# A change to a kernel

A Trainium2 kernel in raw Bass. Each change is traced through the code before it is run; then its result is given, and at the end why.

## The inputs

From the reference program:

~~~python
D_MODEL = 1024
BATCH = 1
SEQ = 128
DEPTH = 2
DEC_BATCH = 1
DEC_SEQ = 512
PAST_LEN = 128
GRID_W = 64
HEAD_DIM = 64
N_HEADS = 8
N_KV_HEADS = 2
ATTN_WIDTH = N_HEADS * HEAD_DIM
KV_WIDTH = N_KV_HEADS * HEAD_DIM
POOL_WIDTH = D_MODEL - ATTN_WIDTH
POOL_WINDOWS = (2, 4, 8, 16)
N_POOL_GROUPS = 4
POOL_GROUP_DIM = POOL_WIDTH // N_POOL_GROUPS
IN_WIDTH = ATTN_WIDTH + 2 * KV_WIDTH + POOL_WIDTH
D_FF = 2816
CONV_WIDTH = 3
Q_BLOCK = 128
ROPE_THETA = 10000.0
EPS = 1e-6
N_MOD = 6
kernel_name = 'hybrid_attn_pool_diffusion_trunk'
_drawn_inputs = setup_inputs
def setup_inputs(seed: int = 0) -> dict:
    key = jax.random.key(seed)
    ks = jax.random.split(key, 24)
    nrm = jax.random.normal
    f32 = jnp.float32
    d = D_MODEL
    return {
        'x_prompt': nrm(ks[0], (BATCH, SEQ, d), f32),
        'x_sample': nrm(ks[1], (DEC_BATCH, DEC_SEQ, d), f32),
        'cache_k': nrm(ks[2], (DEC_BATCH, DEPTH, PAST_LEN, N_KV_HEADS, HEAD_DIM), f32),
        'cache_v': nrm(ks[3], (DEC_BATCH, DEPTH, PAST_LEN, N_KV_HEADS, HEAD_DIM), f32),
        'c': nrm(ks[4], (DEC_BATCH, d), f32),
        'c_ctx': nrm(ks[5], (d,), f32),
        'w_mod': nrm(ks[6], (DEPTH, d, N_MOD * d), f32) * (0.5 * d ** -0.5),
        'b_mod': nrm(ks[7], (DEPTH, N_MOD * d), f32) * 0.01,
        'norm1_g': 1.0 + 0.05 * nrm(ks[8], (DEPTH, d), f32),
        'w_in': nrm(ks[9], (DEPTH, d, IN_WIDTH), f32) * d ** -0.5,
        'q_norm_g': 1.0 + 0.05 * nrm(ks[10], (DEPTH, HEAD_DIM), f32),
        'k_norm_g': 1.0 + 0.05 * nrm(ks[11], (DEPTH, HEAD_DIM), f32),
        'w_pool': nrm(ks[12], (DEPTH, N_POOL_GROUPS, POOL_GROUP_DIM, POOL_GROUP_DIM), f32) * POOL_GROUP_DIM ** -0.5,
        'pool_scale': 1.0 + 0.05 * nrm(ks[13], (DEPTH, POOL_WIDTH), f32),
        'w_out': nrm(ks[14], (DEPTH, d, d), f32) * d ** -0.5,
        'norm2_g': 1.0 + 0.05 * nrm(ks[15], (DEPTH, d), f32),
        'w_up': nrm(ks[16], (DEPTH, d, 2 * D_FF), f32) * d ** -0.5,
        'conv_w': nrm(ks[17], (DEPTH, CONV_WIDTH, 2 * D_FF), f32) * CONV_WIDTH ** -0.5,
        'conv_b': nrm(ks[18], (DEPTH, 2 * D_FF), f32) * 0.01,
        'w_down': nrm(ks[19], (DEPTH, D_FF, d), f32) * D_FF ** -0.5,
        'final_norm_g': 1.0 + 0.05 * nrm(ks[20], (d,), f32),
    }
def setup_inputs(seed=0):
    import zlib
    import numpy as np
    out = dict(_drawn_inputs(seed))
    spreads = {}
    factors = {'cache_k': 8.0,
     'cache_v': 6.665,
     'b_mod': 3.696,
     'q_norm_g': 8.0,
     'pool_scale': 3.926,
     'conv_b': 8.0}
    for name, (base, spread) in spreads.items():
        noise = np.random.default_rng([zlib.crc32(name.encode()), seed]).standard_normal(out[name].shape)
        drawn = base * np.exp(spread * noise) if base else spread * noise
        out[name] = __import__('jax').numpy.asarray(drawn.astype(out[name].dtype))
    for name, factor in factors.items():
        out[name] = (out[name] * factor).astype(out[name].dtype)
    return out
~~~

## The kernel

This version passes the check below. Parts that the changes do not touch are left out, as marked.

~~~python
from contextlib import ExitStack
import numpy as np
import concourse.bass as bass
from concourse import mybir
F32 = mybir.dt.float32
F32R = mybir.dt.float32r
ALU = mybir.AluOpType
ACT = mybir.ActivationFunctionType
AX_X = mybir.AxisListType.X
P = 128
HALF = P // 2
QUAD = 32
# ... lines 13 to 19 left out
def shape_constants(n_prompt, n_sample, head_dim):
    ident = np.eye(P, dtype=np.float32)
# ... lines 22 to 32 left out
    for g, w in enumerate(WINDOWS):
        for s, n in enumerate((n_prompt, n_sample)):
# ... lines 35 to 37 left out
    fold = np.tile(np.eye(QUAD), (P // QUAD, P // QUAD))
    return np.concatenate([
        ident, block, ones, np.cos(angle), (np.sin(angle) * sign),
        np.broadcast_to(edges.reshape(1, -1), (P, edges.size)), fold], axis=1).astype(np.float32)
def build(nc, x_prompt, x_sample, cache_k, cache_v, c, c_ctx, w_mod, b_mod, norm1_g, w_in,
          q_norm_g, k_norm_g, w_pool, pool_scale, w_out, norm2_g, w_up, conv_w, conv_b,
          w_down, final_norm_g, consts, y_prompt, y_sample, new_k, new_v):
    DEPTH, D, IN_WIDTH = w_in.shape
# ... lines 46 to 54 left out
    FF = w_down.shape[1]
    NK = D // P
    NT = T // P
    NQ = AW // P
    NF = FF // P
    NG = 2
    FG = NF // NG
    N_MOD = 6
    SCALE = float(HD) ** -0.5
    assert TP == P and TS % P == 0 and KV == P and PAST == P and NF % NG == 0
# ... lines 65 to 82 left out
    def tile_in(L):
        return L * PER_LAYER
    def tile_out(L):
        return tile_in(L) + N_IN
# ... lines 87 to 90 left out
    OWN = [tile_in(L) + 2 for L in range(DEPTH)] + [tile_up(L, 0) + t for L in range(DEPTH) for t in range(3)]
    UNITS = []
    for b in range(1, NT):
        at = 0 if b == 1 else NH // 2
# ... lines 95 to 101 left out
    GROUP_END = {end: i for i, (end, _, _) in enumerate(GROUPS)}
    with ExitStack() as ctx:
        def sb(name, shape, dt=F32, at=ctx):
            return at.enter_context(nc.sbuf_tensor(name, shape, dt))
        def sem(name):
            return ctx.enter_context(nc.semaphore(name))
# ... lines 108 to 114 left out
        n_const = consts.shape[1]
        cst = sb("cst", [P, n_const])
        ident, head_ones, ones = (cst[:, i * P:(i + 1) * P] for i in range(3))
        cos, sin = (cst[:, 3 * P + i * TS:3 * P + (i + 1) * TS] for i in range(2))
        fold = cst[:, n_const - P:n_const]
        edge = cst[:, 3 * P + 2 * TS:n_const - P].rearrange("p (g s e c) -> p g s e c", g=NPOOL, s=2, e=2)
# ... lines 121 to 144 left out
        with ExitStack() as inputs:
            TX, ROW = T + 2, T + 16
            in_flat = [sb(name, [P, NK * ROW], F32R, at=inputs) for name in ("in_hi", "in_lo")]
            in_hi_x, in_lo_x = [t[:, :].rearrange("p (k t) -> p k t", k=NK) for t in in_flat]
            in_hi, in_lo = [t[:, 0:NK * T].rearrange("p (k t) -> p k t", k=NK) for t in in_flat]
            with ExitStack() as own:
                xin = sb("xin", [P, NT, D], at=own)
                rows = sb("rows", [P, DEPTH, 3, P], at=own)
                cond_rows = sb("cond_rows", [2 * NK, P], at=own)
                N_FIRST = 2 * (NK // 2)
# ... lines 155 to 162 left out
            with ExitStack() as own:
# ... lines 164 to 174 left out
                U_W = U_S + TS + PAD
# ... lines 176 to 190 left out
        pair = [ctx.enter_context(nc.psum_tensor(f"pair{i}", [P, 2 * 512], F32)) for i in range(4)]
        LIN0 = 512 - EDGE
        lin = [pair[i][:, LIN0:LIN0 + T] for i in range(4)]
        lin_x = [pair[i][:, LIN0:LIN0 + TX] for i in range(2)]
        HALVES_X = ((0, EDGE), (EDGE, TX))
        MODP = 832
        V_BMOD, V_CONVB, V_N1, V_N2, V_PS, V_QG, V_KG = (0, 0), (0, 48), (0, 92), (0, 100), (0, 108), (0, 112), (0, 113)
        V_TAP = ((1, 0), (1, NF * 2), (2, 0))
        V_FIN = (2, 44)
        N_ROWS = (114, 88, 52)
        assert 2 * NF == 44 and NK == 8
        def v(L, place, i, n=1):
            return vec[:, L, place[0], ds(place[1] + i, n)]
        s_const, s_rows, s_x = sem("const_loaded"), sem("rows_loaded"), [sem(f"x_loaded{b}") for b in range(5)]
        s_crow = sem("cond_rows_loaded")
        s_vec_t, s_vec = sem("vec_transposed"), sem("vec_ready")
        s_cond, s_eps = sem("cond_ready"), sem("eps_ready")
        s_xt, s_xe, s_xe_dve = sem("x_transposed"), sem("x_evacuated"), sem("x_evacuated_by_vector")
        s_c32, s_c32z = sem("cond_columns_ready"), sem("cond_columns_cleared")
        s_frow, s_fcol, s_fmod = sem("first_rows_copied"), sem("first_columns_done"), sem("first_feature_ready")
# ... lines 211 to 216 stand in the diff
        s_gain, s_mfirst = sem("gain_ready"), sem("first_used")
        s_xsq = sem("x_squares_summed")
        s_mraw = [sem(f"mod_loaded{i}") for i in range(2)]
        s_macc, s_mred, s_mod = sem("mod_accumulated"), sem("mod_reduced"), sem("mod_ready")
        s_mpart = sem("mod_part_summed")
        s_sld, s_second = [sem(f"second_loaded{i}") for i in range(2)], sem("second_used")
        s_srow, s_st = sem("second_rows_copied"), sem("second_transposed")
        s_xupd, s_sq, s_ss, s_ss0 = sem("x_updated"), sem("squares_ready"), sem("squares_summed"), sem("sum_cleared")
        s_stat, s_sd, s_rstd, s_bc = sem("stat_done"), sem("std_ready"), sem("rstd_ready"), sem("rstd_spread")
        s_nt, s_hhi, s_h = sem("normed"), sem("h_hi_ready"), sem("h_ready")
        s_lina, s_xa, s_sqa, s_ssa = sem("lin_a_done"), sem("x_a_updated"), sem("squares_a_ready"), sem("squares_a_summed")
        s_ya, s_yta, s_y7, s_yt7 = sem("y_a_gained"), sem("y_a_transposed"), sem("y_b_gained"), sem("y_b_transposed")
        s_ye7 = sem("y_b_copied")
        s_stata, s_sda, s_rstda, s_bca = sem("stat_a_done"), sem("std_a_ready"), sem("rstd_a_ready"), sem("rstd_a_spread")
        s_nta, s_hhia, s_ha = sem("normed_a"), sem("h_a_hi_ready"), sem("h_a_ready")
        s_qsq, s_qst, s_qsd, s_qrs = sem("qk_squared"), sem("qk_stat"), sem("qk_std"), sem("qk_rstd_ready")
        s_qturn = sem("query_std_transposed")
        s_nrq, s_kn, s_shuf = sem("rq_negated"), sem("key_normed"), sem("qk_shuffled")
# ... lines 235 to 246 left out
        s_first, s_const0 = [sem(f"first_loaded{i}") for i in range(N_FIRST)], sem("ident_loaded")
# ... lines 248 to 263 left out
        def o_place(G):
            _, b, pairs = GROUPS[G]
            at = ((G // 2 + (1 if b == 0 else 0)) % 2) * 512
            src = pair[3][:, at:at + len(pairs) * P].rearrange("p (t c) -> p t c", t=len(pairs))
            return src, (slice(None), slice(pairs[0], pairs[-1] + 1), slice(b * P, (b + 1) * P))
        pooled_place = [lin[2], lin[0], lin[1], lin[2]]
        def turned_place(i):
            return pair[2][:, 0:T] if i < NU - 2 else lin[i % 2]
        def rq_of(sign, i):
            b, h = UNITS[i]
            at = (h // 2 * NT + b) * 2 + h % 2
            return rq[:, sign, at:at + 1]
        def y_place(m):
            return pair[2 + m % 2][:, 0:T]
        def n_copied(b):
            return NK - 2 if b in B_TILES else NK - 1
        def y_rest(b):
            if b in Y_SCALAR:
                at = 512 if b in B_TILES else 768
                return pair[3][:, at:at + n_rest(b) * P]
            at = 512 + (Y_VECTOR.index(b) * 2 * P if b in B_TILES else 0)
            return pair[2][:, at:at + n_rest(b) * P]
        def n_rest(b):
            return NK - n_copied(b)
        def turned_x(b):
# ... lines 289 to 297 stand in the diff
        def up_result(g, j, s):
            return lin[2 + s if g == 0 and isinstance(j, int) and j == 1 else s]
        def e_of(n):
            return E_TILE.index(n) if n in E_TILE else None
        def own_place(n):
            t = n % PER_LAYER
            if t == 2:
                return w_third_in
            return w_own_up[2 * (t - N_IN - N_OUT):2 * (t - N_IN - N_OUT) + 2]
        def adds(i):
            return i * NK - i // 2
        def upd_out(L):
            return L * (1 + NG) * NK
        def upd_down(L, g):
            return upd_out(L) + (1 + g) * NK
        @block.sync
        def _(sp):
            def load_w(n, s, src, nk):
                if not isinstance(n, int) or n >= 2:
                    sp.wait_ge(s_wlo, n - 1)
                sp.dma_start(w_raw[:, s, 0:nk, :], src).then_inc(s_raw[s], 16)
            def load_mod(C, k, s):
                if C is None:
                    return
                if not isinstance(k, int) or unit(C, k) >= 2:
                    sp.wait_ge(s_macc, 2 * k + (2 * unit(C, 0) - 2))
                L, ch = C // N_MOD, C % N_MOD
                sp.dma_start(mod_raw[:, s, :], w_mod[L, ds(k * P, P), ch * D:(ch + 1) * D]).then_inc(s_mraw[s], 16)
            def load_first(f):
                if f == 4:
                    sp.wait_ge(s_mfirst, 1)
                elif f == 5:
                    sp.wait_ge(s_mfirst, 3)
                elif f == 6:
                    sp.wait_ge(s_h, 2 * NK)
                ch, at = (1, f) if f < NK // 2 else (0, f - NK // 2)
                src = w_mod[0][:, ch * D + at * 2 * P:ch * D + (at + 1) * 2 * P]
                sp.dma_start(first_place[f], src.rearrange("(i p) n -> p i n", p=P)).then_inc(s_first[f], 16)
            def load_second(k):
                if k == 0:
                    sp.wait_ge(s_xsq, NT)
                elif k > 1:
                    sp.wait_ge(s_second, k - 1)
                sp.dma_start(second_place[k % 2], w_mod[0, k * P:(k + 1) * P, 2 * D:4 * D]).then_inc(s_sld[k % 2], 16)
            def load_in(L, n):
# ... lines 343 to 364 stand in the diff
            load_first(6)
            load_first(7)
            for L in range(DEPTH):
                if L > 0:
                    sp.wait_ge(s_o, L * NU)
                sp.dma_start(past[:, 0, :], cache_k[0, L].rearrange("t h d -> t (h d)")).then_inc(s_past, 16)
                sp.dma_start(past[:, 1, :], cache_v[0, L].rearrange("t h d -> t (h d)")).then_inc(s_past, 16)
                sp.dma_start(wp[:, :, :], w_pool[L].rearrange("g c d -> c g d")).then_inc(s_wp, 16)
                for n in range(N_IN):
                    if L == 0 and 2 <= n < NK:
                        load_second(n)
                    if n + 4 < N_IN:
                        load_in(L, n + 4)
                    else:
                        load_out(L, n + 4 - N_IN)
                if L == 0:
                    sp.wait_ge(s_second, NK)
                    for s in range(2):
# ... lines 383 to 402 left out
                for g in range(NG):
                    A, B, C = mlp_chunks(L, g)
                    with sp.Fori(2, 5) as j:
# ... lines 406 to 412 left out
                    with sp.Fori(7, 10) as j:
# ... lines 414 to 432 left out
                    elif L + 1 < DEPTH:
                        for n in range(4):
                            load_in(L + 1, n)
            for i, b in enumerate(Y_VECTOR):
                sp.wait_ge(s_yn, i + 1)
                dst = y_prompt[0] if b == 0 else y_sample[0, (b - 1) * P:b * P, :]
                sp.dma_start(dst, yout[:, b, :]).then_inc(s_out, 16)
            sp.wait_ge(s_out, 16 * (NT + 2 * DEPTH))
        @block.gpsimd
        def _(pool):
# ... lines 443 to 470 left out
            for L in range(DEPTH):
                if L > 0:
                    pool.wait_ge(s_lin, tile_in(L))
                else:
# ... lines 475 to 477 left out
                    pool.wait_ge(s_vec, 2)
# ... lines 479 to 484 left out
                for g in range(NPOOL):
                    pool.wait_ge(s_u, 2 * (L * NPOOL + g + 1))
                    src, lo, hi = u[:, g, :], 0, U_W
                    for r in range(g + 1):
# ... lines 489 to 495 left out
                        pool.tensor_tensor(dst[:, lo:hi], src[:, lo - left:hi - left], src[:, lo + right:hi + right],
                                           ALU.add).then_inc(s_tstep, 1)
                        done += 1
                        src = dst
                    pool.wait_ge(s_tstep, done)
                    for s, (at, n) in enumerate(((U_P, TP), (U_S, TS))):
                        for e_, a0 in enumerate((at, at + n - PAD)):
                            pool.tensor_tensor(src[:, a0:a0 + PAD], src[:, a0:a0 + PAD], edge[:, g, s, e_, :],
# ... lines 504 to 547 left out
        def _(act_e):
            def hi(n, s, nk):
# ... lines 550 to 552 left out
                act_e.activation(w_hi[:, s, 0:nk, :], w_raw[:, s, 0:nk, :], ACT.Copy).then_inc(s_whi, 1)
# ... lines 554 to 559 left out
            def hi_at(base, i, s, nk):
                act_e.wait_ge(s_raw[s], 16 * (i + (base // 2 + 1)))
                act_e.wait_ge(s_lin, 2 * i + (base + s - 1))
                act_e.activation(w_hi[:, s, 0:nk, :], w_raw[:, s, 0:nk, :], ACT.Copy).then_inc(s_whi, 1)
            def squares(i, upd, m):
# ... lines 565 to 567 left out
                elif i > 1:
# ... lines 569 to 590 left out
            def norm(i, L, which, n, upd, early, after):
# ... lines 592 to 601 left out
                        act_e.wait_ge(s_nta, (i - 1) * NK + k + 1)
                        act_e.activation(in_hi[:, k, a:b], norm_t[:, k % 2, a:b], ACT.Identity,
                                         bias=mod[:, L, 3 * which, ci, k:k + 1]).then_inc(s_hhia, 1)
                    if k == after[0]:
                        if not early:
                            hi(n + 2, 0, NK)
                        squares_b(i, upd, NK - 2)
                    if k == after[1]:
                        squares_b(i, upd, NK - 1)
                if not early:
                    hi(n + 3, 1, NK)
                std_b(i)
                hi_own(n + 4)
                for k in range(NK):
                    for ci, a, b in SEG_B:
                        act_e.wait_ge(s_nt, 2 * (i * NK + k) + 1 + ci)
                        act_e.activation(in_hi[:, k, a:b], norm_t[:, k % 2, a:b], ACT.Identity,
                                         bias=mod[:, L, 3 * which, ci, k:k + 1]).then_inc(s_hhi, 1)
                if early:
# ... lines 621 to 626 stand in the diff
            act_e.wait_ge(s_vec_t, 1)
            act_e.wait_ge(s_c32z, 1)
            act_e.activation(cond_cols[:, :, 0:2], pair[2][0:P, 0:2 * NK].rearrange("p (c k) -> p k c", c=2),
                             ACT.Silu).then_inc(s_c32, 1)
            act_e.activation(cond[:, :, :].rearrange("p a b -> p (a b)"), pair[2][0:P, 0:2 * NK], ACT.Silu).then_inc(s_cond, 1)
            act_e.preload_act_table(ACT.Sqrt)
            for src, at in ((q_norm_g, 112), (k_norm_g, 113)):
# ... lines 634 to 644 stand in the diff
                    act_e.wait_ge(s_xsq, b - 1)
                act_e.activation(mod_raw[:, b % 2, :], xin[:, b, :],
                                 ACT.Square, accum_out=rtok[:, b:b + 1]).then_inc(s_xsq, 1)
            act_e.wait_ge(s_eps, 2)
            act_e.wait_ge(s_xsq, NT)
            act_e.activation(rtok[:, :], rtok[:, :], ACT.Sqrt, bias=eps[:, 0:1], scale=1.0 / D).then_inc(s_sd, 1)
            def first_row(f):
                act_e.wait_ge(s_mfirst, f + 1)
                if f >= 2:
                    act_e.wait_ge(s_fcol, f - 1)
                act_e.activation(first_rows[:, f % 2, :], first_bank(f), ACT.Copy).then_inc(s_frow, 1)
            def columns(i):
                act_e.wait_ge(s_vec_t, i + 2)
                for L, t, at in ROW_PLACE[i]:
                    ins = act_e.activation(vec[:, L, t, 0:N_ROWS[t]], pair[2][:, at:at + N_ROWS[t]], ACT.Copy)
                ins.then_inc(s_vec, 1)
            act_e.wait_ge(s_xt, NT)
            act_e.activation(x[:, NK // 2:NK, (NT - 1) * P:T], turned_x(NT - 1)[:, NK // 2:NK, :], ACT.Copy).then_inc(s_xe, 1)
            first_row(0)
            columns(0)
            hi(0, 0, NK)
            for k in range(NK):
                act_e.wait_ge(*((s_fmod, k + 1) if k < NK - 1 else (s_gain, 1)))
                act_e.wait_ge(s_nt, 2 * (k + 1))
                for ci, a, b in SEG:
                    act_e.activation(in_hi_x[:, k, a:b], xhat[:, k, a:b], ACT.Copy,
# ... lines 671 to 679 stand in the diff
                def k_std():
                    act_e.wait_ge(s_qst, 2 * L + 1)
                    act_e.activation(k_rstd[:, :], lin[2], ACT.Sqrt, bias=eps[:, 0:1], scale=1.0 / HD).then_inc(s_qsd, 1)
                def q_std():
                    act_e.wait_ge(s_qst, 2 * L + 2)
                    act_e.activation(std_rows, pair[3][:, 0:T], ACT.Sqrt, bias=eps[:, 1:2],
                                     scale=1.0 / (HD * SCALE ** 2)).then_inc(s_qsd, 1)
                def q_hi(e, heads=(0, 1)):
                    act_e.wait_ge(s_qk, L * NE + e + 1)
                    for i in heads:
                        a = i * HALF
                        act_e.activation(q_st[a:a + HALF, 2 * (e - 1) + i, :], qk[a:a + HALF, e % 3, :],
                                         ACT.Copy).then_inc(s_qs_hi, 1)
                for n in range(N_IN):
                    N = tile_in(L) + n
                    act_e.wait_ge(s_lin, N + 1)
                    e = e_of(n)
                    shifted = L == 0 and n >= IN_K
# ... lines 698 to 710 left out
                    if e is not None:
# ... lines 712 to 714 left out
                        elif L > 0:
# ... lines 716 to 720 left out
                        elif e > 3:
# ... lines 722 to 724 left out
                        elif e == 0:
# ... lines 726 to 728 left out
                    elif n == IN_V:
# ... lines 730 to 739 left out
                    if L == 0 and n == 2:
                        act_e.wait_ge(s_mod, 2)
                        act_e.activation(in_hi_x[:, :, T:TX], mod[:, 0, 0, :, :].rearrange("p c k -> p k c"),
# ... lines 743 to 776 left out
                for i in range(NU + 4):
# ... lines 778 to 795 left out
                    if i - 4 in GROUP_END:
                        src, dst = o_place(GROUP_END[i - 4])
                        act_e.wait_ge(s_o, L * NU + i - 3)
                        act_e.activation(in_hi[dst], src, ACT.Copy).then_inc(s_ohi, 1)
# ... lines 800 to 809 left out
                for g in range(NG):
                    def up_iter(j, nxt, nk, L=L, g=g):
                        n = (L * NG + g) * FG + j
                        base = tile_up(L, g)
                        for s in range(2):
# ... lines 815 to 820 left out
                            act_e.activation(conv[:, s, :], up_result(g, j, s), ACT.Identity, bias=v(L, V_CONVB, s * NF + g * FG + j),
                                             scale=v(L, V_TAP[1], s * NF + g * FG + j)).then_inc(s_ctr, 1)
                            if isinstance(nxt, int):
                                if g > 0 or j > 0:
                                    hi(nxt + s, s, nk)
                            else:
                                hi_at(base + 2, j, s, nk)
# ... lines 828 to 884 left out
        def _(dve):
# ... lines 886 to 889 left out
            def o_low(L, G):
                src, dst = o_place(G)
                dve.wait_ge(s_ohi, L * NO + G + 1)
                dve.tensor_tensor(in_lo[dst], src, in_hi[dst].bitcast(F32), ALU.subtract).then_inc(s_olo, 1)
            def lo(n, s, nk):
                dve.wait_ge(s_whi, n + 1)
                if isinstance(n, int) and n in OWN:
                    hi_, lo_ = own_place(n)
                    dve.tensor_tensor(lo_, w_raw[:, s, 0:nk, :], hi_.bitcast(F32), ALU.subtract).then_inc(s_wlo, 1)
                    return
                dve.tensor_tensor(w_lo[:, s, 0:nk, :], w_raw[:, s, 0:nk, :], w_hi[:, s, 0:nk, :].bitcast(F32),
# ... lines 901 to 1052 left out
            def first_mod(f):
                dve.wait_ge(s_fcol, f + 1)
                part = first_bank(f).rearrange("p (t j r) -> p t r j", t=2, j=4)
                dve.tensor_reduce(first_sum[:, f % 2, :, :], part[:, :, 0:2, :], AX_X, ALU.add).then_inc(s_fsum, 1)
                dve.wait_ge(s_fsum, f + 1)
# ... lines 1058 to 1068 left out
            def shift_low():
                dve.wait_ge(s_shift_hi, 1)
                dve.tensor_tensor(in_lo_x[:, :, T:TX], mod[:, 0, 0, :, :].rearrange("p c k -> p k c"),
                                  in_hi_x[:, :, T:TX].bitcast(F32), ALU.subtract).then_inc(s_shift, 1)
            dve.wait_ge(s_bc, 1)
            scaled_x(0)
            dve.wait_ge(s_vec, 1)
# ... lines 1076 to 1082 left out
            for k in range(NK):
                for ci, a, b in SEG:
                    dve.wait_ge(s_hhi, 2 * k + 1 + ci)
                    dve.scalar_tensor_tensor(out=in_lo_x[:, k, a:b], in0=xhat[:, k, a:b], scalar=gain[:, 0, 0, ci, k:k + 1],
                                             in1=in_hi_x[:, k, a:b].bitcast(F32), op0=ALU.mult,
# ... lines 1088 to 1092 left out
            for L in range(DEPTH):
# ... lines 1094 to 1136 left out
                for n in range(N_IN):
                    N = tile_in(L) + n
                    dve.wait_ge(s_lin, N + 1)
                    if n < NPOOL:
                        if n == 0:
                            dve.wait_ge(s_upad, 3 * (L + 1))
                        src = lin[2 if n == 2 else n % 2]
                        dve.tensor_copy(u[:, n, U_P:U_P + TP], src[:, 0:TP]).then_inc(s_u, 1)
                        dve.tensor_copy(u[:, n, U_S:U_S + TS], src[:, TP:T]).then_inc(s_u, 1)
# ... lines 1146 to 1163 left out
                    if n == IN_Q + 1:
                        for g in range(KV // HD):
                            for i, a in enumerate((g * HALF, (1 - g) * HALF)):
# ... lines 1167 to 1231 left out
                for g in range(NG):
                    base = tile_up(L, g)
                    A, B, C = mlp_chunks(L, g)
                    def up_iter(j, nxt, nk, chunk=None, j0=0, L=L, g=g, base=base):
                        n = (L * NG + g) * FG + j
                        for s in range(2):
                            dve.wait_ge(s_ctr, 2 * n + s + 1)
                            tap = 4 * (2 * n + s)
                            for r, (t, sh) in enumerate(((0, -1), (2, 1))):
                                for ci, a, b in SEG:
                                    d0, d1 = (a + 1, b) if sh < 0 else (a, b - 1)
                                    if r == 1:
                                        dve.wait_ge(s_tap, tap + ci + 1)
                                    ins = dve.scalar_tensor_tensor(
                                        out=conv[:, s, d0:d1], in0=up_result(g, j, s)[:, d0 + sh:d1 + sh],
                                        scalar=v(L, V_TAP[t], s * NF + g * FG + j), in1=conv[:, s, d0:d1],
                                        op0=ALU.mult, op1=ALU.add).then_inc(s_tap, 1)
                            if isinstance(nxt, int):
                                if g > 0 or j > 0:
                                    lo(nxt + s, s, nk)
                            else:
                                lo(2 * j + (base + 2 + s), s, nk)
# ... lines 1254 to 1315 left out
        def _(pe):
            def split_matmul(dst, s, k, rhs_hi, rhs_lo, kk, first, last, halves=HALVES):
                passes = ((w_hi, rhs_hi), (w_hi, rhs_lo), (w_lo, rhs_hi))
                for r, (w, rhs) in enumerate(passes):
                    for a, e in halves:
                        ins = pe.matmul(dst[:, a:e], w[:, s, k, :], rhs[:, kk, a:e],
                                        start=first and r == 0, stop=last and r == 2)
                return ins
            def linear(n, s, nk, rhs_hi, rhs_lo, dst=None, wait_k=None, order=None, halves=HALVES):
                pe.wait_ge(s_wlo, n + 1)
                order = list(order or range(nk))
                for k in order:
                    if wait_k is not None:
                        wait_k(k)
                    ins = split_matmul(lin[s] if dst is None else dst, s, k, rhs_hi, rhs_lo, k, k == order[0], k == order[-1],
                                       halves)
                ins.then_inc(s_lin, 1)
            def product(dst, w, rhs, start, stop, halves=HALVES):
# ... lines 1334 to 1346 stand in the diff
                        if k == 0:
                            pe.wait_ge(s_wlo, n + s + 1)
                        product(lin[s], w_lo[:, s, k, :], rhs_hi[:, k, :], False, False)
                    between(k)
                    wait_lo(k)
                    for s in range(2):
                        ins = product(lin[s], w_hi[:, s, k, :], rhs_lo[:, k, :], False, k == nk - 1)
                        if k == nk - 1:
                            ins.then_inc(s_lin, 1)
            def linear_third(n, nk, rhs_hi, rhs_lo, dst):
                w, w_low = own_place(n)
                pe.wait_ge(s_whi, n + 1)
                for k in range(nk):
                    product(dst, w[:, k, :], rhs_hi[:, k, :], k == 0, False)
                    product(dst, w[:, k, :], rhs_lo[:, k, :], False, False)
                pe.wait_ge(s_wlo, n + 1)
                for k in range(nk):
                    ins = product(dst, w_low[:, k, :], rhs_hi[:, k, :], False, k == nk - 1)
                ins.then_inc(s_lin, 1)
            HALF_A, HALF_B = HALVES[1:], HALVES[:1]
            def last_two(i, n, upd, nk, rhs_hi, rhs_lo, order, C):
                for s in range(2):
# ... lines 1369 to 1373 left out
                    for at, k in enumerate(order):
                        if s == 1 and at == nk // 2:
                            mod_reduce(C)
                        for r, (w, rhs) in enumerate(((w_hi, rhs_hi), (w_hi, rhs_lo), (w_lo, rhs_hi))):
                            ins = product(lin[s], w[:, s, k, :], rhs[:, k, :], at == 0 and r == 0,
                                          at == nk - 1 and r == 2, part(i, 0)[4])
                    ins.then_inc(s_lina, 1)
                for s in range(2):
                    for at, k in enumerate(order):
# ... lines 1383 to 1389 left out
                        for r, (w, rhs) in enumerate(((w_hi, rhs_hi), (w_hi, rhs_lo), (w_lo, rhs_hi))):
                            ins = product(lin[s], w[:, s, k, :], rhs[:, k, :], at == 0 and r == 0,
                                          at == nk - 1 and r == 2, part(i, 1)[4])
# ... lines 1393 to 1443 left out
            def stat_half(i, half):
# ... lines 1445 to 1454 left out
                for p, squares in enumerate(parts):
                    if p == 1:
                        pe.wait_ge(*((s_sqa, 2 * i) if half == 0 else (s_sq, i * NK)))
                    for b in tiles:
                        ins = pe.matmul(pair[3][:, b:b + 1], squares[:, b * P:(b + 1) * P], ones[:, 0:1],
                                        start=p == 0 and b == tiles[0], stop=p == len(parts) - 1, skip_group_check=True)
                ins.then_inc(s_stata if half == 0 else s_stat, 1)
            def spread_tiles(tiles):
                for b in tiles:
                    ins = pe.matmul(lin[3][:, b * P:(b + 1) * P], rtok[:, b:b + 1].to_broadcast([P, P]), ident,
                                    start=True, stop=True)
                return ins
            def spread_half(i, half):
                if half == 0:
                    pe.wait_ge(s_rstda, i)
                    spread_tiles(A_TILES).then_inc(s_bca, 1)
                else:
                    pe.wait_ge(s_rstd, i + 1)
                    spread_tiles(B_TILES).then_inc(s_bc, 1)
# ... lines 1474 to 1479 stand in the diff
                          start=True, stop=True).then_inc(s_mred, 1)
            def keep_busy(n, dst=pair[2][:, 0:P]):
                for _ in range(n):
                    pe.matmul(dst, ident, ident, start=True, stop=True)
            def y_transpose(m):
                pe.wait_ge(s_y, m + 1)
                if m >= 2:
                    pe.wait_ge(s_ye, m - 1)
                for b in range(NT):
                    ins = pe.transpose(y_place(m)[:, b * P:(b + 1) * P], yf[:, m % 2, b * P:(b + 1) * P], ident)
                ins.then_inc(s_yt, 1)
            def y_transpose_a():
                pe.wait_ge(s_ya, 2)
                pe.wait_ge(s_ye, NK - 2)
                for b in part(2 * DEPTH, 0)[2]:
                    for m in (NK - 2, NK - 1):
                        ins = pe.transpose(y_rest(b)[:, m % 2 * P:(m % 2 + 1) * P], yf[:, m % 2, b * P:(b + 1) * P], ident)
                ins.then_inc(s_yta, 1)
            def y_transpose_b(m):
                pe.wait_ge(s_y7, m - (NK - 3))
                pe.wait_ge(s_ye, NK - 2)
                if m == NK - 1:
                    pe.wait_ge(s_yn, 2)
                    pe.wait_ge(s_yns, 1)
                for t, b in enumerate(part(2 * DEPTH, 1)[2]):
                    dst = pair[2][:, t * P:(t + 1) * P] if m == NK - 2 else y_rest(b)
                    ins = pe.transpose(dst, yf[:, m % 2, b * P:(b + 1) * P], ident)
                ins.then_inc(s_yt7, 1)
            y_hooks = {(0, 0): lambda: y_transpose(NK - 3), (0, 6): y_transpose_a, (1, 8): lambda: y_transpose_b(NK - 2)}
            def h_wait(i):
                return (lambda k: pe.wait_ge(s_hhi, 2 * (i * NK + k + 1)),
                        lambda k: pe.wait_ge(s_h, 2 * (i * NK + k + 1)))
# ... lines 1512 to 1523 stand in the diff
                    ins = pe.matmul(first_bank(f)[i * QUAD:(i + 1) * QUAD, :], cond_cols[:, k, :], first_place[f][:, k, :],
                                    start=k < 4, stop=k >= 4)
                ins.then_inc(s_mfirst, 1)
            def first_columns(f):
                pe.wait_ge(s_frow, f + 1)
# ... lines 1529 to 1539 stand in the diff
                ins.then_inc(s_vec_t, 1)
            def mod_second(k):
                pe.wait_ge(s_sld[k % 2], 16 * (k // 2 + 1))
                for j in range(4):
# ... lines 1544 to 1550 stand in the diff
            pe.wait_ge(s_cond, 1)
            for b in range(NT):
                pe.wait_ge(s_x[b], 16)
                if b >= 2:
                    pe.wait_ge(s_xe_dve, b - 1)
                for k in range(NK):
                    ins = pe.transpose(turned_x(b)[:, k, :], xin[:, b, k * P:(k + 1) * P], ident)
                ins.then_inc(s_xt, 1)
            pe.wait_ge(s_rstd, 1)
            spread_tiles(range(NT)).then_inc(s_bc, 1)
# ... lines 1561 to 1566 stand in the diff
            def q_stats(L):
                pe.wait_ge(s_qsq, (L + 1) * NE)
                if L == 0:
                    pe.wait_ge(s_mod, 4)
                for a, e_ in ((0, 512), (512, T)):
                    for j in range(NQ):
                        ins = pe.matmul(pair[3][j * QUAD:(j + 1) * QUAD, a:e_], head_ones[:, 0:P:P // QUAD],
                                        sq_place[1 + j][:, a:e_], start=True, stop=True)
                ins.then_inc(s_qst, 1)
            def q_turned(L):
                pe.wait_ge(s_qsd, 2 * L + 2)
                for b in range(NT):
                    ins = pe.transpose(pair[3][:, b * P:(b + 1) * P], std_rows[:, b * P:(b + 1) * P], ident)
                ins.then_inc(s_qturn, 1)
            for L in range(DEPTH):
# ... lines 1582 to 1600 stand in the diff
                    linear_third(tile_in(L) + 2, NK, in_hi_x, in_lo_x, lin[2])
                    first_columns(4)
                    first_columns(5)
                else:
                    first_three(2 * L, tile_in(L), [(w_hi[:, s, :, :], w_lo[:, s, :, :]) for s in range(2)] + [w_third_in],
                                False)
                for n in range(3, N_IN):
                    if n - 2 < IN_K:
                        pe.wait_ge(s_u, 2 * (L * NPOOL + n - 1))
                    else:
                        pe.wait_ge(s_free, L * (N_IN - NPOOL) + n - 1 - IN_K)
                    def second_turned(k):
                        if k == NK // 2:
                            pe.wait_ge(s_srow, 1)
                            for t in range(4):
                                ins = pe.transpose(pair[3][:, 512 + t * P:512 + (t + 1) * P], second_rows[:, t * P:(t + 1) * P], ident)
                            ins.then_inc(s_st, 1)
                    def shift_sums(k):
                        if k == 2:
                            first_sums(6)
                            first_sums(7)
                        if k == 4:
                            pe.wait_ge(s_fsum, 6)
# ... lines 1624 to 1627 left out
                    if L == 0 and n >= IN_K:
                        if n == IN_K:
                            pe.wait_ge(s_shift, 1)
                        linear(tile_in(L) + n, n % 2, NK, in_hi_x, in_lo_x, dst=lin_x[n % 2],
                               wait_k=second_turned if n == NK + 1 else None, halves=HALVES_X)
                    else:
                        linear(tile_in(L) + n, n % 2, NK, *((in_hi_x, in_lo_x) if L == 0 else (in_hi, in_lo)),
# ... lines 1635 to 1641 left out
                    if n == IN_Q:
# ... lines 1643 to 1645 left out
                        for b in range(NT):
                            pe.transpose(pair[2][:, b * P:(b + 1) * P], v_feat[:, b * P:(b + 1) * P], ident)
                        pe.transpose(pair[2][:, T:T + P], past[:, 0, :], ident).then_inc(s_vt, 1)
                    if n == IN_Q + 2:
                        pe.wait_ge(s_pk, L + 1)
                        pe.wait_ge(s_kn, L + 1)
                        pe.transpose(pair[2][:, T:T + P], keys[:, 0:P], ident).then_inc(s_kt, 1)
# ... lines 1653 to 1655 left out
                for g in range(NPOOL):
# ... lines 1657 to 1659 left out
                    elif g < 3:
# ... lines 1661 to 1673 left out
                def scores(i):
# ... lines 1675 to 1687 left out
                    for kc, oc, n in runs:
                        for r, kk in enumerate((k_hi, k_lo)):
# ... lines 1690 to 1692 left out
                def transpose_prob(i):
# ... lines 1694 to 1698 left out
                    elif i < NU - 2:
                        pe.wait_ge(s_pte, un)
                    for kt in range(1 if UNITS[i][0] == 0 else NT):
                        ins = pe.transpose(turned_place(i)[:, kt * P:(kt + 1) * P], prob[i % 3][:, kt * P:(kt + 1) * P], ident)
# ... lines 1703 to 1746 left out
                for i in range(NU + 4):
# ... lines 1748 to 1751 left out
                    if i == 3:
                        keep_busy(3, pair[2][:, MODP:MODP + P])
                    if i == 4:
                        keep_busy(3, pair[3][:, P:2 * P])
# ... lines 1756 to 1811 left out
_INS = ['x_prompt', 'x_sample', 'cache_k', 'cache_v', 'c', 'c_ctx', 'w_mod', 'b_mod', 'norm1_g', 'w_in', 'q_norm_g',
        'k_norm_g', 'w_pool', 'pool_scale', 'w_out', 'norm2_g', 'w_up', 'conv_w', 'conv_b', 'w_down', 'final_norm_g']
def kernel(**inputs):
# ... lines 1815 to 1830 left out
    for i, shape in enumerate(outs):
# ... lines 1832 to 1835 left out
~~~

## The check

Each version is built for the chip and then run in the instruction-level simulator with its race detector on. The run must end, and the outputs must be finite and agree with the reference within bounds. A version can fail by a data race, a semaphore race, a deadlock, NaN or inf, wrong values, a read of memory that it has not written, or a refusal by the build. The simulator fills memory that was never written with NaN and refuses most reads of bytes that still belong to an earlier tile. The race detector takes semaphore waits and drains, with what follows from them, as order. Queue order serves between TensorE's matmuls and transposes, except in the row-tile case below; on another engine it does not order a compute instruction's write after an earlier compute instruction's read, whatever the distance. It also counts as data races, when nothing orders them, two engines on one PSUM bank and 32-partition quadrant, reads included; two matmuls from different row tiles of one tiling mode into one bank and quadrant; and two Pool instructions in which different Q7 cores both read or both write the same 16 partitions, the cores being counted from each operand's start partition. A wait on an engine's compute instruction covers its earlier compute instructions. Most reads of SBUF or PSUM bytes last written under another tensor's name are refused, padding included.

## Change 1, to the kernel above

~~~diff
--- before.py
+++ after.py
@@ -211,6 +211,7 @@
         s_fgain, s_fsum = sem("first_gain_ready"), sem("first_columns_summed")
         s_shift, s_shift_hi = sem("shift_split"), sem("shift_hi")
         s_shift_out = sem("shift_columns_copied")
+        s_fold, s_late_rows = sem("fold_loaded"), sem("late_rows_loaded")
         s_raw = [sem(f"w_loaded{i}") for i in range(2)]
         s_whi, s_wlo = sem("w_hi_ready"), sem("w_lo_ready")
         s_lin, s_free = sem("lin_done"), sem("lin_free")
@@ -289,9 +290,10 @@
             return pair[b % 2][:, :].rearrange("p (k c) -> p k c", k=NK)
         def first_bank(f):
             p = pair[3] if f in (4, 5) else pair[2]
-            return p[:, f % 2 * 512:f % 2 * 512 + 2 * P]
+            at = 512 if f in (2, 5, 7) else 0
+            return p[:, at:at + 2 * P]
         ROW_PLACE = [[(0, 0, 512)], []]
-        at = 0
+        at = 512 + N_ROWS[0]
         for L, t in ((0, 1), (0, 2), (1, 0), (1, 1), (1, 2)):
             ROW_PLACE[1].append((L, t, at))
             at += N_ROWS[t]
@@ -343,22 +345,24 @@
                 load_w(tile_in(L) + n, n % 2, w_in_v[L][:, :, IN_COLUMN[n]:IN_COLUMN[n] + P], NK)
             def load_out(L, m):
                 load_w(tile_out(L) + m, m % 2, w_out_v[L][:, :, m * P:(m + 1) * P], NK)
-            for i, src in enumerate((c_ctx, c.rearrange("a d -> (a d)"))):
-                sp.dma_start(cond_rows[i * NK:(i + 1) * NK, :], src.rearrange("(r c) -> r c", c=P)).then_inc(s_crow, 16)
-            sp.dma_start(ident, consts[:, 0:P]).then_inc(s_const0, 16)
-            sp.dma_start(fold, consts[:, n_const - P:n_const]).then_inc(s_const0, 16)
             for b in range(NT):
                 src = x_prompt[0] if b == 0 else x_sample[0, (b - 1) * P:b * P, :]
                 sp.dma_start(xin[:, b, :], src).then_inc(s_x[b], 16)
             load_first(0)
-            for n in range(2):
-                load_in(0, n)
+            load_in(0, 0)
+            for tap, (t, at) in enumerate(V_TAP):
+                sp.dma_start(rows[at:at + 2 * NF, :, t, :],
+                             conv_w[:, tap, :].rearrange("l (r c) -> r l c", c=P)).then_inc(s_late_rows, 16)
+            for L in range(DEPTH):
+                sp.dma_start(rows[44:44 + NK, L, 2, :], final_norm_g.rearrange("(r c) -> r c", c=P)).then_inc(s_late_rows, 16)
+            load_in(0, 1)
             for f in range(1, NK // 2):
                 load_first(f)
             load_in(0, 2)
             load_first(4)
             load_first(5)
             load_in(0, 3)
+            sp.dma_start(fold, consts[:, n_const - P:n_const]).then_inc(s_fold, 16)
             sp.dma_start(cst[:, P:n_const - P], consts[:, P:n_const - P]).then_inc(s_const, 16)
             load_second(0)
             load_second(1)
@@ -621,6 +625,9 @@
                     act_e.wait_ge(s_raw[1], 16 * slot_loads(n + 5, 1))
                     act_e.wait_ge(s_lin, n + 2)
                     act_e.activation(w_hi[:, 1, 0:NK, :], w_raw[:, 1, 0:NK, :], ACT.Copy).then_inc(s_whi, 1)
+            act_e.dma_start(ident, consts[:, 0:P]).then_inc(s_const0, 16)
+            for i, src in enumerate((c_ctx, c.rearrange("a d -> (a d)"))):
+                act_e.dma_start(cond_rows[i * NK:(i + 1) * NK, :], src.rearrange("(r c) -> r c", c=P)).then_inc(s_crow, 16)
             for src, at, n, t in ((b_mod, 0, 48, 0), (conv_b, 48, 44, 0), (norm1_g, 92, NK, 0), (norm2_g, 100, NK, 0),
                                   (pool_scale, 108, NPOOL, 0)):
                 act_e.dma_start(rows[at:at + n, :, t, :], src.rearrange("l (r c) -> r l c", c=P)).then_inc(s_rows, 16)
@@ -634,11 +641,6 @@
                 for i in range(2):
                     act_e.dma_start(rows[at:at + 1, :, 0, i * HD:(i + 1) * HD],
                                     src.rearrange("l (r c) -> r l c", r=1)).then_inc(s_rows, 16)
-            for tap, (t, at) in enumerate(V_TAP):
-                act_e.dma_start(rows[at:at + 2 * NF, :, t, :],
-                                conv_w[:, tap, :].rearrange("l (r c) -> r l c", c=P)).then_inc(s_rows, 16)
-            for L in range(DEPTH):
-                act_e.dma_start(rows[44:44 + NK, L, 2, :], final_norm_g.rearrange("(r c) -> r c", c=P)).then_inc(s_rows, 16)
             for b in range(NT):
                 act_e.wait_ge(s_x[b], 16)
                 if b >= 2:
@@ -671,9 +673,10 @@
                                      scale=gain[:, 0, 0, ci, k:k + 1]).then_inc(s_hhi, 1)
                 if k == 0:
                     hi(1, 1, NK)
+                if k == 1:
+                    columns(1)
                 if k in (1, 3, 5):
                     first_row((k + 1) // 2)
-            columns(1)
             for L in range(DEPTH):
                 if L == 0:
                     hi_own(tile_in(L) + 2)
@@ -1334,13 +1337,11 @@
                 for a, e in halves:
                     ins = pe.matmul(dst[:, a:e], w, rhs[:, a:e], start=start, stop=stop)
                 return ins
-            def linear_pair(n, nk, rhs_hi, rhs_lo, wait_hi, wait_lo, ahead, middle, between):
+            def linear_pair(n, nk, rhs_hi, rhs_lo, wait_hi, wait_lo, ahead, between):
                 for k in range(nk):
                     ahead(k)
                     wait_hi(k)
                     for s in range(2):
-                        if s == 1:
-                            middle(k)
                         if k == 0:
                             pe.wait_ge(s_whi, n + s + 1)
                         product(lin[s], w_hi[:, s, k, :], rhs_hi[:, k, :], k == 0, False)
@@ -1474,6 +1475,7 @@
             def mod_reduce(C):
                 if C is None:
                     return
+                pe.wait_ge(s_fold, 16)
                 pe.wait_ge(s_mpart, C - 3)
                 pe.wait_ge(s_mod, C)
                 pe.matmul(pair[2][:, MODP:MODP + 2 * D // QUAD], fold, mod_part[:, :, :].rearrange("p i b -> p (i b)"),
@@ -1512,12 +1514,16 @@
             def first_sums(f):
                 pe.wait_ge(s_first[f], 16)
                 if f == 1:
-                    pe.wait_ge(s_vec, 1)
+                    pe.wait_ge(s_fsum, 1)
+                elif f == 2:
+                    pe.wait_ge(s_vec, 2)
+                elif f == 3:
+                    pe.wait_ge(s_fsum, 2)
                 elif f == 4:
                     pe.wait_ge(s_nt, 2 * NK)
                 elif f == 6:
                     pe.wait_ge(s_u, 6)
-                if f >= 2:
+                if f >= 4:
                     pe.wait_ge(s_fsum, f - 1)
                 for k in range(NK):
                     i = k % 4
@@ -1529,11 +1535,9 @@
                 for t in range(2):
                     ins = pe.transpose(first_bank(f)[:, t * P:(t + 1) * P], first_rows[:, f % 2, t * P:(t + 1) * P], ident)
                 ins.then_inc(s_fcol, 1)
-            N_ROW_DMAS = 5 + 4 + 3 + DEPTH
+            N_ROW_DMAS = 5 + 4
             def rows_turned(i):
-                pe.wait_ge(s_rows, 16 * N_ROW_DMAS)
-                if i == 1:
-                    pe.wait_ge(s_fsum, 3)
+                pe.wait_ge(*((s_rows, 16 * N_ROW_DMAS) if i == 0 else (s_late_rows, 16 * (3 + DEPTH))))
                 for L, t, at in ROW_PLACE[i]:
                     ins = pe.transpose(pair[2][:, at:at + N_ROWS[t]], rows[0:N_ROWS[t], L, t, :],
                                        ident[0:N_ROWS[t], 0:N_ROWS[t]])
@@ -1544,7 +1548,7 @@
                     ins = pe.matmul(pair[3][j * QUAD:(j + 1) * QUAD, 512:1024], cond_cols[:, k, :],
                                     second_place[k % 2][:, j * 512:(j + 1) * 512], start=k == 0, stop=k == NK - 1)
                 ins.then_inc(s_second, 1)
-            pe.wait_ge(s_const0, 16 * 2)
+            pe.wait_ge(s_const0, 16)
             pe.wait_ge(s_crow, 16 * 2)
             pe.transpose(pair[2][:, 0:2 * NK], cond_rows[:, :], ident[0:2 * NK, 0:2 * NK]).then_inc(s_vec_t, 1)
             pe.wait_ge(s_c32, 1)
@@ -1561,6 +1565,7 @@
             first_sums(0)
             rows_turned(0)
             first_columns(0)
+            rows_turned(1)
             def k_stat(L):
                 pe.wait_ge(s_qsq, L * NE + 1)
                 product(lin[2], head_ones, sq_place[0], True, True).then_inc(s_qst, 1)
@@ -1582,19 +1587,14 @@
                 if L == 0:
                     pe.wait_ge(s_xe_dve, NT)
                     pe.wait_ge(s_xe, 1)
-                    keep_busy(15, pair[0][:, 0:P])
+                    keep_busy(4, pair[0][:, 0:P])
                     def first_ahead(k):
                         if k in (1, 3, 5):
                             first_columns((k + 1) // 2)
-                    def first_middle(k):
-                        if k == 0:
-                            first_sums(1)
                     def first_between(k):
-                        if k in (2, 4):
+                        if k in (0, 2, 4):
                             first_sums(k // 2 + 1)
-                        if k == 6:
-                            rows_turned(1)
-                    linear_pair(tile_in(L), NK, in_hi_x, in_lo_x, *h_wait(2 * L), first_ahead, first_middle, first_between)
+                    linear_pair(tile_in(L), NK, in_hi_x, in_lo_x, *h_wait(2 * L), first_ahead, first_between)
                     first_sums(4)
                     first_sums(5)
                     pe.wait_ge(s_vec, 2)
~~~

### Trace

1. Hunks in order.
   - New semaphores `s_fold` and `s_late_rows`.
   - `first_bank` puts f = 0, 1, 3, 4, 6 at column 0 and f = 2, 5, 7 at column 512. `ROW_PLACE[1]` starts at 512 + 114 instead of 0.
   - SP queue: the `cond_rows` and `ident` loads leave, `fold` moves late, `conv_w`/`final_norm_g` rows arrive under `s_late_rows`, and `load_in(0, 1)` follows them.
   - ACT queue: gains the `ident` and `cond_rows` DMAs, and loses the `conv_w`/`final_norm_g` ones.
   - ACT compute: `columns(1)` moves from after the k loop to k == 1.
   - `linear_pair` loses `middle`.
   - `mod_reduce` waits on `s_fold`.
   - `first_sums` gets new waits.
   - `rows_turned` loses `s_fsum` 3, and `N_ROW_DMAS` becomes 9.
   - `s_const0` wait becomes 16.
   - `rows_turned(1)` moves to right after `first_columns(0)`.
   - `keep_busy` 15 becomes 4, and `first_sums(1)` moves to `between(0)`.

2. PSUM layout. Each `pair[i]` is `[P, 2 * 512]` F32, which is 4 KiB per partition or two 2 KiB banks. Four of them fill the 16 KiB, so columns 0–511 of `pair[2]` are one bank (A) and 512–1023 the next (B). `ROW_PLACE[0]` takes 512–626. `ROW_PLACE[1]` takes 626–714, 714–766, 766–880, 880–968 and 968–1020. The end, 1020, fits in 1024, and nothing crosses a bank. Every row-turn column now lies in bank B; before the change, `ROW_PLACE[1]` lay at 0–394 in bank A.

3. DMA counts. `s_rows` gets 5 loads plus 2 × 2 for `q_norm_g`, `k_norm_g`, so 9 × 16 = 144, matching `5 + 4`. `s_late_rows` gets 3 + DEPTH = 5 loads, or 80, matching `16 * (3 + DEPTH)`. `s_const0` gets one load, 16. `s_crow` gets two, 32. Each waits for the full total; the Trainium skill's DMA page warns that when two DMAs in flight share a semaphore, a wait for a smaller count can pass before the first has fully landed. These close.

4. Are the rows that `rows_turned(1)` reads written? (0,1) and (1,1) read 88 rows: taps at 0–43 and 44–87 of t = 1. The t = 2 blocks read 52 rows: tap 2 at 0–43 and `final_norm_g` at 44–51. (1,0) reads 114 rows from `s_rows`, which PE waited for in `rows_turned(0)`. `ident` is awaited at `pe.wait_ge(s_const0, 16)`. This closes.

5. `first_bank` reuse. f = 0 is summed into bank A at 0–255, copied by `first_row(0)`, written back by `first_columns(0)` after `s_frow` 1, and reduced by `first_mod(0)`, which raises `s_fsum` to 1. `first_sums(1)` overwrites bank A after `s_fsum` 1. f = 2 enters bank B after `s_vec` 2, so both `columns` reads are over. f = 3 returns to bank A after `s_fsum` 2. f = 4, 5 sit in the two banks of `pair[3]`; f = 6, 7 follow `s_u` 6 and `s_fsum` 5 and 6. Those accesses are ordered.

6. Can the moved `columns(1)` deadlock? ACT at k = 1 needs `s_fmod` 2; each f covers 2 * P columns, two feature blocks, so f = 0 serves k = 0 and 1 (the body of `first_mod` is partly left out). Then `columns(1)` needs `s_vec_t` 3, which PE raises before `linear_pair`. Then `first_row(1)` needs `s_mfirst` 2, raised in `between(0)` once `s_hhi` for k = 0, `s_whi` and `s_fsum` 1 arrive. PE's `ahead(1)` needs `s_frow` 2, which follows. In `between(2)`, `first_sums(2)` needs `s_vec` 2, already issued at ACT's k = 1. At k = 4, `first_sums(3)` needs `s_fsum` 2, and `first_columns(3)` at k = 5 precedes the need of k = 6. No cycle shows.

7. Is `rows_turned(1)` in bank B ordered after ACT's `columns(0)`, which reads bank B?
   - PE order: `first_sums(0)`, `rows_turned(0)` (bank B 512–626, `s_vec_t` becomes 2), `first_columns(0)` (waits `s_frow` 1), `rows_turned(1)` (writes bank B 626–1020).
   - ACT order: `first_row(0)` raises `s_frow` to 1, then `columns(0)` waits `s_vec_t` 2 and reads `pair[2][:, 512:626]` on all partitions, raising `s_vec` to 1.
   - The only wait in `rows_turned(1)` is `s_late_rows` 80. The SP DMAs behind it follow x loads, `load_first(0)` and `load_in(0, 0)`, and for those arguments none takes a wait.
   - The `s_frow` 1 wait covers `first_row(0)` and earlier ACT work. `columns(0)` comes after it on the ACT queue, so it is not covered.

8. Does a reverse order exist, with `rows_turned(1)` finished before `columns(0)`? `columns(0)` waits for `s_vec_t` 2, not 3, so it may run beside the third increment. Neither direction is ordered. The columns are disjoint, but the Trainium skill's PSUM page says two engines on one bank and quadrant collide even at disjoint columns. Transposes of row blocks fill all 128 partitions, so every quadrant is shared.

9. What guarded this earlier? The removed wait in `first_sums(1)`, `pe.wait_ge(s_vec, 1)`, kept PE out of bank B until `columns(0)` was done, and the old `rows_turned(1)` came after it and used bank A. The new `s_vec` wait sits in `first_sums(2)`, later than `rows_turned(1)` in PE order, so it comes too late.

10. Remaining places. `fold` is awaited in `mod_reduce`; other uses of it may stand in left-out lines. ACT's `first_row(1)` reads bank A while PE may write bank B at f = 2: separate banks. DVE's reduce of f = 0 reads bank A while `rows_turned(1)` writes bank B: separate. `keep_busy(4, pair[0])` stays behind the `s_xe` waits. `act_e.dma_start` of plain loads is HWDGE and legal.

11. Weighing. Counts, bank reuse of the sums and the wait chain close. What remains is the PE write of `rows_turned(1)` against the ACT read of `columns(0)` in `pair[2]`'s upper bank. No semaphore orders the two in either direction, so a detector that goes by waits should report it on every schedule, early in the run. The forecast is a data race by PSUM bank conflict.

Verdict before the run: it fails with a data race (chance of passing: 5 in 100).

### Result

The version failed with a data race.

~~~text
PsumBankConflict: PSUM bank conflict (core 0): Activation READ(pair2) and the earlier PE WRITE(pair2) both use PSUM bank 5, partitions 0-31, and nothing orders them: the earlier instruction is PE instruction #61 and engine Activation is only synchronized with PE instructions through #55.
Prior Instruction I-6182 :  PE Matmult out=[dt.float32@pair2_set+880:[[1024, 128], [1, 88]]] in=[dt.float32@cst_set:[[1664, 88], [1, 88]], dt.float32@rows_set+512:[[768, 88], [1, 128]]] start_tensor_calc=True stop_tensor_calc=True is_transpose=True tile_size=(128, 128) tile_position=(0, 0) 
Current Instruction I-1212 : ACT Activation wait:S[vec_transposed]>=2 out=[dt.float32@vec_set:[[768, 128], [1, 114]]] in=[dt.float32@pair2_set+512:[[1024, 128], [1, 114]], 0, 1, 0] func=ActivationFunctionType.Copy  update:S[vec_ready]++1
~~~

## Trying a fix

Step 7 found it: bank 5 is the upper bank of `pair2`. PE #61 is the `+880`, 88-column transpose of `rows_turned(1)`. The Activation read of 114 columns is `columns(0)`, whose wait for 2 covers only #55. PE needs `s_vec` 1 before `rows_turned(1)`.

~~~diff
--- before.py
+++ after.py
@@ -1566,4 +1566,5 @@
             rows_turned(0)
             first_columns(0)
+            pe.wait_ge(s_vec, 1)
             rows_turned(1)
             def k_stat(L):
~~~

`columns(0)` raises `s_vec` to 1 after its read of the upper bank, and it needs only `s_vec_t` 2, which `rows_turned(0)` has already raised. So the wait orders the pair without a cycle, and `columns(1)` still brings 2 before `first_sums(2)`. No count changes. The remaining risk is a fault hidden behind this one, such as a left-out user of `fold` or a left-out wait on `s_const0` or `s_rows`. Chance of passing: 87 in 100.

The patched version passed the check.

The pass confirms that the wait on `s_vec` removes the reported conflict and that no deadlock or hidden fault shows in the simulator; the patched version was not run on a chip. It is a cure. It gives up the overlap of `rows_turned(1)` with `columns(0)`. The wait could also stand inside `rows_turned` for `i == 1`.

## Why change 1 failed

The rule comes from the message and the Trainium skill's PSUM page: two engines may not use one bank and quadrant at once, even at disjoint columns. Before the change, `rows_turned(1)` wrote from column 0, in the other bank, and the upper bank's next user, `first_sums(1)`, waited for `s_vec` 1. On a chip an overlap raises `PSUM_COLLISION` and corrupts the read; whether the two overlap there was not run.

The trace in hindsight. Steps 7 and 8 decided it: `s_frow` 1 does not cover `columns(0)`, and `s_vec_t` 2 does not cover `rows_turned(1)`. One point of step 10 is false but does not bear on the verdict: PE cannot write bank B at f = 2 while `first_row(1)` reads bank A, because `first_columns(1)` in `ahead(1)` waits for `s_frow` 2 before `between(2)` runs `first_sums(2)`. The column sums of step 2 recount correctly. Step 6 leaves out the `s_wlo` waits in `linear_pair` ahead of `between(0)`, and rests partly on the left-out body of `first_mod`; the pass of the patched version, with the same `columns(1)` place, shows no deadlock there in the simulator. Step 10's doubt about other uses of `fold` is likewise settled for the simulator by that pass. The trace named no second fault.

To carry over. When a change moves PSUM results into another bank and drops or delays a semaphore wait, list every other engine's reads and writes of that bank in the quadrants written, and check that waits order each of them against the new write, before it or after it, even at disjoint columns.
